# A change to a kernel

A Trainium2 kernel in Tile. Each change is traced through the code before it is run; then its result is given, and at the end why.

## The inputs

From the reference program:

~~~python
D_MODEL = 1024
BATCH = 1
SEQ = 1024
DEPTH = 2
N_META = 16
RMS_EPS = 1e-6
D_FF = 4 * D_MODEL
N_EVEN = (DEPTH + 1) // 2
N_ODD = DEPTH // 2
RWKV_HEAD = 64
RWKV_WIDTH = D_MODEL // 2
RWKV_HEADS = RWKV_WIDTH // RWKV_HEAD
DECAY_RANK = 64
ICLR_RANK = 64
GATE_RANK = 128
GN_EPS = RWKV_HEAD * 1e-5
POOL_WIDTH = D_MODEL - RWKV_WIDTH
POOL_WINDOWS = (2, 4, 8, 16)
POOL_GROUPS = len(POOL_WINDOWS)
POOL_GROUP_W = POOL_WIDTH // POOL_GROUPS
SHIFT_WIDTH = 3 * RWKV_WIDTH + DECAY_RANK + ICLR_RANK + GATE_RANK
EVEN_IN = SHIFT_WIDTH + POOL_WIDTH
RWKV_SPLITS = (RWKV_WIDTH, 2 * RWKV_WIDTH, 3 * RWKV_WIDTH,
               3 * RWKV_WIDTH + DECAY_RANK, 3 * RWKV_WIDTH + DECAY_RANK + ICLR_RANK)
DIFF_HEADS = 8
DIFF_HEAD = D_MODEL // (2 * DIFF_HEADS)
DIFF_IN = 3 * D_MODEL
SUBLN_EPS = 1e-5
ROPE_THETA = 10000.0
Q_BLOCK = 128
kernel_name = 'hybrid_rwkv7_pool_diffattn'
_drawn_inputs = setup_inputs
def setup_inputs(seed: int = 0) -> dict:
    key = jax.random.key(seed)
    ks = jax.random.split(key, 24)
    nrm = lambda i, shape, s: jax.random.normal(ks[i], shape, jnp.float32) * s
    RW = RWKV_WIDTH
    return {
        'x': nrm(0, (BATCH, SEQ, D_MODEL), 1.0),
        'meta': nrm(1, (N_META, D_MODEL), 1.0),
        'norm_g': 1.0 + nrm(2, (DEPTH, 4, D_MODEL), 0.1),
        'mlp_w1': nrm(3, (DEPTH, D_MODEL, D_FF), D_MODEL ** -0.5),
        'mlp_w2': nrm(4, (DEPTH, D_FF, D_MODEL), D_FF ** -0.5),
        'ev_w_in': nrm(5, (N_EVEN, D_MODEL, EVEN_IN), D_MODEL ** -0.5),
        'ev_mu': jax.random.uniform(ks[6], (N_EVEN, SHIFT_WIDTH), jnp.float32),
        'ev_w0': jax.random.uniform(ks[7], (N_EVEN, RW), jnp.float32, -4.0, 1.0),
        'ev_w_up': nrm(8, (N_EVEN, DECAY_RANK, RW), 0.5 * DECAY_RANK ** -0.5),
        'ev_a0': nrm(9, (N_EVEN, RW), 0.1),
        'ev_a_up': nrm(10, (N_EVEN, ICLR_RANK, RW), ICLR_RANK ** -0.5),
        'ev_g_up': nrm(11, (N_EVEN, GATE_RANK, RW), GATE_RANK ** -0.5),
        'ev_k_k': 0.85 + nrm(12, (N_EVEN, RW), 0.05),
        'ev_k_a': 1.0 + nrm(13, (N_EVEN, RW), 0.05),
        'ev_r_k': nrm(14, (N_EVEN, RWKV_HEADS, RWKV_HEAD), 0.1),
        'ev_ln_w': 1.0 + nrm(15, (N_EVEN, RW), 0.1),
        'ev_ln_b': nrm(16, (N_EVEN, RW), 0.02),
        'ev_pool_w': nrm(17, (N_EVEN, POOL_GROUPS, POOL_GROUP_W, POOL_GROUP_W), POOL_GROUP_W ** -0.5),
        'ev_pool_scale': 1.0 + nrm(18, (N_EVEN, POOL_WIDTH), 0.1),
        'ev_w_out': nrm(19, (N_EVEN, D_MODEL, D_MODEL), D_MODEL ** -0.5),
        'od_w_in': nrm(20, (N_ODD, D_MODEL, DIFF_IN), D_MODEL ** -0.5),
        'od_lambda': nrm(21, (N_ODD, 4, DIFF_HEAD), 0.1),
        'od_subln_w': 1.0 + nrm(22, (N_ODD, 2 * DIFF_HEAD), 0.1),
        'od_w_out': nrm(23, (N_ODD, D_MODEL, D_MODEL), D_MODEL ** -0.5),
    }
def setup_inputs(seed=0):
    import zlib
    import numpy as np
    out = dict(_drawn_inputs(seed))
    spreads = {}
    factors = {'ev_w_up': 3.534, 'ev_a0': 3.536, 'ev_k_k': 5.806, 'ev_ln_b': 4.498}
    for name, (base, spread) in spreads.items():
        noise = np.random.default_rng([zlib.crc32(name.encode()), seed]).standard_normal(out[name].shape)
        drawn = base * np.exp(spread * noise) if base else spread * noise
        out[name] = __import__('jax').numpy.asarray(drawn.astype(out[name].dtype))
    for name, factor in factors.items():
        out[name] = (out[name] * factor).astype(out[name].dtype)
    return out
~~~

## The kernel

This version passes the check below. Parts that the changes do not touch are left out, as marked.

~~~python
import contextlib
import itertools
import math
import concourse.bass as bass
from concourse import mybir
F32 = mybir.dt.float32
F32R = mybir.dt.float32r
AF = mybir.ActivationFunctionType
ALU = mybir.AluOpType
PSUM = bass.MemoryType.PSUM
DRAM = bass.MemoryType.DRAM
P = 128
T = 1040
NM = 16
KT = 8
CH = ((0, 348), (348, 346), (694, 346))
QS = (tuple((260 * q, 260) for q in range(4)), tuple((16 + 256 * q, 256) for q in range(4)))
CW = 348
PAD = 48
TP = 1088
C = 64
NCH = 17
PARTS = ((0, 5), (5, 9), (9, 13), (13, 17))
C_G = 0
C_MU = 64
C_W0 = 78
C_A0 = 82
C_KK = 86
C_KA = 90
C_RK = 94
C_LNW = 98
C_LNB = 102
C_PS = 106
C_SUB = 110
NPAR = 111
K_ID = 0
K_ONE = 128
K_CAU = 260
K_EPS = 256
NCON = 388
EPS = (1e-6, 1e-5, 1e-36, C * 1e-5)
B_BLK = 0
B_MA = 128
B_MB = 256
B_M4 = 448
B_ML = 576
B_CEN = 704
B_EYE = 768
B_RM = 832
# ... lines 50 to 56 stand in the diff
class Later:
    def __init__(self, f):
        self.f = f
    def __getitem__(self, k):
        return Later(lambda: self.f()[k])
    def __call__(self):
        return self.f()
class Flow:
    def __init__(self, tc):
        self.tc, self.log = tc, []
        self.tasks, self.wrote, self.read = [], {}, {}
        self.fine, self.begin, self.given = False, {}, {}
    def add(self, eng, cost, fn, r, w, port=False, size=0, tail=0.0):
        deps = set()
        for x in r:
            if x in self.wrote:
                deps.add(self.wrote[x])
        for x in w:
            deps |= self.read.get(x, set())
            if x in self.wrote:
                deps.add(self.wrote[x])
        i = self.push(eng, cost, fn, deps, port, size, tail)
        for x in r:
            self.read.setdefault(x, set()).add(i)
        for x in w:
            self.wrote[x] = i
            self.read[x] = set()
    def push(self, eng, cost, fn, deps, port=False, size=0, tail=0.0):
        self.tasks.append((eng, cost, fn, deps, port, size, tail))
        return len(self.tasks) - 1
    def pe(self, cost, fn, r=(), w=()):
        self.add("PE", cost, fn, r, w)
    def act(self, n, fn, r=(), w=(), k=1, tail=0.0):
        self.add("ACT", n / 1200 + .12 * k, fn, r, w, tail=tail)
    def dve(self, n, fn, r=(), w=(), k=1, ps=False, tail=0.0):
        self.add("DVE", n / 960 + (.13 if ps else .09) * k, fn, r, w, not ps, tail=tail)
    def dma(self, fn, size, r=(), w=(), eng="SP"):
        self.add(eng, .42, fn, r, w, False, size)
    def order(self):
        T = self.tasks
        succ = [[] for _ in T]
        for i, t in enumerate(T):
            for d in t[3]:
                succ[d].append(i)
        delay = lambda e, same: (AFTER[e][same] if self.fine else 0.0 if same else .3)
        span = [t[1] + (2.2 + t[5] / 350e3 if t[5] else delay(t[0], False)) for t in T]
        rank = [0.0] * len(T)
        for i in range(len(T) - 1, -1, -1):
            rank[i] = span[i] + max([rank[j] for j in succ[i]], default=T[i][6])
        left = [len(t[3]) for t in T]
        ready = [self.given.get(i, 0.0) for i in range(len(T))]
        free = {**dict.fromkeys(("PE", "ACT", "DVE", "POOL", "SP"), 0.0), **self.begin}
        cand = {e: [] for e in free}
        port = bus = 0.0
        for i in range(len(T)):
            if not left[i]:
                cand[T[i][0]].append(i)
        out = []
        while len(out) < len(T):
            best = None
            for e, c in cand.items():
                if not c:
                    continue
                at = [max(free[e], ready[i], port if T[i][4] else 0.0) for i in c]
                lo = min(at)
                i = max((i for i, a in zip(c, at) if a <= lo + 1e-9), key=lambda i: rank[i])
                if best is None or lo < best[0]:
                    best = lo, e, i
            lo, e, i = best
            cand[e].remove(i)
            cost, shared, size = T[i][1], T[i][4], T[i][5]
            end = lo + cost
            free[e] = end
            if shared:
                port = end
            if size:
                bus = max(bus, end) + size / 350e3
                end = bus + 2.0
            out.append(i)
            self.log.append((lo, end, free[e], i))
            for j in succ[i]:
                left[j] -= 1
# ... lines 139 to 163 left out
class Recorder:
# ... lines 165 to 170 left out
    def group(self, whole=False):
# ... lines 172 to 174 left out
        if calls:
            w = [x for c in calls for x in c[4]]
            self.keep(calls[0][0], sum(c[1] for c in calls), [c[2] for c in calls], [x for c in calls for x in c[3]], [x.tensor[:] for x in w[:1]] if whole else w, False, 0)
# ... lines 178 to 216 left out
    def call(self, eng, op, args, kw):
# ... lines 218 to 242 left out
        elif eng == "ACT":
# ... lines 244 to 249 left out
            cost += sum(.09 for k in ("scale", "bias") if hasattr(kw.get(k), "ap"))
# ... lines 251 to 280 left out
class Trunk:
    def __init__(self, tc, A):
# ... lines 283 to 293 left out
        self.first = {}
# ... lines 295 to 326 left out
    def mm3(self, ps, ws, xs, first=True, last=True):
        nc = self.nc
        n = len(ws)
        for i, ((wh, wl), (xh, xl)) in enumerate(zip(ws, xs)):
            with self.group():
                nc.tensor.matmul(ps, wh, xh, start=(first and i == 0), stop=False)
# ... lines 333 to 340 left out
        W = self.quarters[0][1]
        return [self.opa[2 * c + k // 4][:, W * x:W * x + W] for x in (k % 4 * 2, k % 4 * 2 + 1)]
    def split(self, src, W, pair, lo_eng=None):
# ... lines 344 to 354 left out
    def sumsq(self, acc, src, W, k, tag="sq"):
        nc = self.nc
        sq = self.tmp(tag, 4 if tag == "sq" else 3)
        nc.scalar.activation(sq[:, :W], src, AF.Square)
        if k % 2 == 0:
            self.sq_even[tag] = sq
        else:
            (nc.gpsimd if k in () else nc.vector).tensor_tensor(sq[:, :W], sq[:, :W], self.sq_even[tag][:, :W], op=ALU.add)
        if k % 2 == 1 and k >= 2:
            self.sum_up(acc, W, k - 1)
        if k % 2:
            self.sq_pair = sq
        if k == KT - 1:
            self.sq_last = (acc, W, sq)
    def sum_up(self, acc, W, k):
        self.nc.tensor.matmul(acc, self.con[:, K_ONE:K_ONE + P], self.sq_pair[:, :W], start=k <= 2, stop=False)
    def flush(self):
        if self.sq_last:
            acc, W, sq = self.sq_last
            self.sq_last = None
            self.nc.tensor.matmul(acc, self.con[:, K_ONE:K_ONE + P], sq[:, :W], start=False, stop=True)
# ... lines 376 to 396 left out
    def rsqrt(self, ps, n, eps, y, t):
# ... lines 398 to 400 left out
        nc.scalar.activation(t, y, AF.Square)
# ... lines 402 to 422 left out
    def entry(self, hsrc, first):
        nc = self.nc
        hn, hv = [], []
        for c, (t0, W) in enumerate(self.ch):
# ... lines 427 to 430 left out
            if c == 0:
                ws = [self.weights(self.A["w_in"][mt], lo=nc.vector) for mt, _ in first]
# ... lines 433 to 438 left out
        def back(c):
            for (mt, out), w in zip(first, ws):
                self.project_c(mt, w, hn, c, out)
        for c, (t0, W) in enumerate(self.ch):
# ... lines 443 to 450 left out
    def early(self, xs, wsrc, part, nk, ne):
# ... lines 452 to 480 left out
    def late(self, l, xs, part, hin, hmid, hout, pre, rsb):
        nc, tc, A = self.nc, self.tc, self.A
        tt, stt = nc.vector.tensor_tensor, nc.vector.scalar_tensor_tensor
# ... lines 484 to 494 left out
        small = lambda i, dt: rp.tile([P, NH], dt, tag=f"tt{i}", name=self.nm("tt"))
        def later(make, dt, n):
            made = {}
            def get(i):
                if i not in made:
                    made[i] = make(i, dt)
                return made[i]
            return [Later(lambda i=i: get(i)) for i in range(n)]
        def use(x):
            return x() if isinstance(x, Later) else x
        self.opb += [rp.tile([P, 4 * NH], F32R, name=self.nm("opb")) for _ in range(6 - len(self.opb))]
        R = self.R + [rp.tile([P, 2, 1024], F32, name="raw")]
        WP, opa, opb = self.WP, self.opa, self.opb
        if rsb is None:
            rsb = rp.tile([P, 2 * NH], F32, name="rsb")
        S = [rp.tile([P, NH], F32, name=f"ss{i}") for i in (0, 1)]
        TT = [small(i, F32) for i in range(3)]
        temps = list(TT)
        H = [big(i, F32) for i in (0, 1)]
        AC = [rp.tile([P, KT, NH], F32, name=f"ac{i}") for i in (0, 1)]
        PS = [pp.tile([P, NS, 512], F32, name=f"bank{i}") for i in range(NB)]
        rs = [rsb[:, NH * h:NH * h + NH] for h in (0, 1)]
        ones = self.con[:, K_ONE:K_ONE + P]
        flat = lambda t: t.rearrange("p k t -> p (k t)")
        sv = (lambda t: t.rearrange("p (s t) -> p s t", s=2)) if NS == 2 else (lambda t: t)
        self.bank, self.cell, self.sqt = -1, -1, 0
        held = set()
        marks = sorted({0, NH, 2 * NH} | {NH // 2, NH + NH // 2} | {x for t0, W in chunks + ends for x in (t0 - off, t0 - off + W)})
        cells = list(zip(marks, marks[1:]))
        def bank():
            while True:
                self.bank = (self.bank + 1) % NB
                b = self.bank
                if not held & {(b, s) for s in range(NS)}:
                    break
            return (PS[b][:, :, :SUB] if NS == 2 else PS[b][:, 0]), [("P", b, s) for s in range(NS)]
        def half(n, last=False):
            while True:
                self.cell = (self.cell + 1) % 8
                b, s = self.cell // NS, self.cell % NS
                if (b, s) not in held and (not last or b == NB - 1):
                    break
            return PS[b][:, s, :n], [("P", b, s)]
        def nC(e, mt, u, v):
            return [("A", e, mt, a) for a, b in cells if a < v and b > u]
        def nA(e, k):
            return nC(e, k // 2, k % 2 * NH, k % 2 * NH + NH)
        def nM(h, k, u=0, v=NH):
            o = k % 2 * NH
            return nC(h, k // 2, o + u, o + v)
        def nH(i):
            return [("H", i, k) for k in range(4)]
        xcut = sorted({CW * i for i in range(7)} | {NH // 2 * k for k in range(9)} | {512 * k for k in range(5)})
        def nX(x, u, v):
            return [("X", x, a) for a in xcut[:-1] if u <= a < v]
        def nO(o, k):
            return nX(OP[o], NH * k, NH * k + NH)
        def nO4(o):
            return nX(OP[o], 0, 4 * NH)
        def nhx(i, x):
            return nX(("A", i // 3), (i % 3 * 2 + x) * CW, (i % 3 * 2 + x) * CW + CW)
        def nxq(c, k):
            u = k % 4 * NH
            return nX(("A", 2 * c + k // 4), u, u + NH)
        OP = ((("A", 0), ("B", 5), ("A", 3), ("B", 4), ("A", 1), ("B", 0), ("A", 2), ("B", 1), ("A", 6), ("B", 2), ("A", 5), ("B", 3), ("A", 4), ("A", 7)),
              (("A", 0), ("B", 5), ("A", 1), ("A", 3), ("A", 5), ("B", 0), ("A", 6), ("B", 1), ("A", 7), ("B", 2), ("B", 3), ("B", 4), ("A", 2), ("A", 4)))[l]
        eighth = (8, 0)[l]
        O = [{"A": opa, "B": opb}[a][i][:, :4 * NH].rearrange("p (k t) -> p k t", k=4) for a, i in OP]
        m = AC
        F = Flow(tc)
        F.fine = True
        n = self.lw_n
        rl = [[("L", i, 0), ("L", i, 1)] + [c for b, a in self.lw_at[i] for c in nX(("B", b), 0, 4 * NH)] for i in range(len(n))]
        for i in range(len(n)):
            hi, lo = self.lw(i)
            if True:
                z = ("R", i % 4 // 2, i % 2)
                raw = R[i % 4 // 2][:, i % 2, :n[i]]
                if i > 1:
                    F.dma(lambda raw=raw, i=i: nc.sync.dma_start(raw, self.lw_src(l, i)), n[i] * 512, w=[z])
                F.act(n[i], lambda raw=raw, hi=hi: nc.scalar.copy(hi, raw), r=[z], w=[("L", i, 0)])
                F.dve(n[i], lambda raw=raw, hi=hi, lo=lo: tt(lo, raw, hi.bitcast(F32), op=ALU.subtract), r=[z, ("L", i, 0)], w=[("L", i, 1)])
            if i < 2:
                F.dma(lambda h=i: nc.sync.dma_start(m[h][:, :ne], self.rows(part, off + NH * h, NH)), ne * P * 4 * NH, w=sum((nM(i, k) for k in range(ne)), []))
        def square(srcs, dst, n, rd, first, out):
            if first:
                F.act(n, lambda: nc.scalar.activation(dst, srcs, AF.Square), r=rd, w=out)
                return
            i = self.sqt % 2
            self.sqt += 1
            sq = temps[i][:, :n]
            F.act(n, lambda: nc.scalar.activation(use(sq), srcs, AF.Square), r=rd, w=[("T", i)])
            F.dve(n, lambda: tt(dst, dst, use(sq), op=ALU.add), r=[("T", i)] + out, w=out)
        def mms(parts, r, names, start=True):
            def go():
                for ps, ws, xs, n in parts:
                    for i, ((wh, wl), (xh, xl)) in enumerate(zip(ws, xs)):
                        for j, (x, y) in enumerate(((wh, xh), (wl, xh), (wh, xl))):
                            nc.tensor.matmul(ps, use(x), use(y), start=start and i == j == 0, stop=i == len(ws) - 1 and j == 2, skip_group_check=not start)
            F.pe(sum(3 * len(ws) * (n / 2400 + .014) for ps, ws, xs, n in parts), go, r=r + ([] if start else names), w=names)
        def hold(b):
            held.update(x[1:] for x in b[1])
            return b
        def free_up(b):
            held.difference_update(x[1:] for x in b[1])
        def summed(acc, src, n, rd, k):
            i = self.sqt % 2
            self.sqt += 1
            sq = temps[i][:, :n]
            F.act(n, lambda: nc.scalar.activation(use(sq), src, AF.Square), r=rd, w=[("T", i)])
            row_sum(acc[0], acc[1], sq, [("T", i)], n, k == 0, k == KT - 1)
        def tiles(c):
            W = NH // 2
            h, u = c // 2, c % 2 * W
            x = xs[c]
            for k in range(KT):
                ps, np_ = half(W)
                if k < ne:
                    mms([(ps, [(hi[:, k * P:(k + 1) * P], lo[:, k * P:(k + 1) * P]) for hi, lo in (self.lw(0), self.lw(1))], x[6:], W)],
                        rl[0] + rl[1] + nxq(c, 6) + nxq(c, 7), np_)
                else:
                    mms([(ps, self.wslices(self.lw(k - ne + 2), KT), x, W)], rl[k - ne + 2] + [z for q in range(KT) for z in nxq(c, q)], np_)
                mk, nm = m[h][:, k, u:u + W], nM(h, k, u, u + W)
                if k < ne:
                    F.dve(W, lambda mk=mk, ps=ps: tt(mk, mk, ps, op=ALU.add), r=np_ + nm, w=nm, ps=True)
                else:
                    F.act(W, lambda mk=mk, ps=ps: nc.scalar.copy(mk, ps), r=np_ + nm, w=nm)
                if c % 2:
                    square(m[h][:, k], S[h], NH, nM(h, k), k == 0, [("S", h)])
        def row_sum(acc, names, src, rd, n, first=True, last=True):
            def go():
                if len(acc.shape) == 3:
                    for s in range(2):
                        nc.tensor.matmul(acc[:, s], ones, use(src)[:, SUB * s:SUB * s + SUB], start=first, stop=last)
                else:
                    nc.tensor.matmul(acc, ones, use(src), start=first, stop=last)
            F.pe(2 * n / 1200 + .03, go, r=rd + ([] if first else names), w=names)
        def rsqrt(acc, names, n, y0, t0, ny, nt):
            vw = sv if len(acc.shape) == 3 else (lambda t: t)
            def a():
                y, t = vw(use(y0)), vw(use(t0))
                nc.scalar.activation(y, acc, AF.Ln, scale=1.0 / 1024, bias=self.con[:, K_EPS:K_EPS + 1])
                nc.scalar.activation(y, y, AF.Exp, scale=-0.5)
                nc.scalar.activation(t, y, AF.Square)
            def v():
                y, t = vw(use(y0)), vw(use(t0))
                stt(t, acc, 1e-6 * 1024, t, op0=ALU.add, op1=ALU.mult)
                stt(y, t, -3.0 * 1024, y, op0=ALU.add, op1=ALU.mult)
            F.act(3 * n, a, r=names, w=[ny, nt], k=3)
            F.dve(2 * n, v, r=names + [ny, nt], w=[ny, nt], k=2)
        def hk_loads(h):
            for q in (0, 1):
                F.dma(lambda q=q: nc.sync.dma_start(H[q], self.rows(hin, off + NH * h, NH)[:, 4 * q:4 * q + 4]), P * 16 * NH, w=nH(q))
        def scale(h):
            acc, names = bank()
            row_sum(acc, names, S[h], [("S", h)], NH)
            rsqrt(acc, names, NH, TT[2], TT[1], ("T", 2), ("T", 1))
        def norms(h):
            y = TT[2]
            rows = self.rows(hmid, off + NH * h, NH)
            acc, names = hold(bank())
            for k in range(KT):
                mk, q, nm = m[h][:, k], k // 4, nM(h, k)
                F.dve(NH, lambda mk=mk, k=k: stt(mk, mk, self.gcol(l, 1, k), y, op0=ALU.mult, op1=ALU.mult), r=nm + [("T", 2)], w=nm)
                F.dve(NH, lambda mk=mk, k=k, q=q: tt(mk, mk, H[q][:, k % 4], op=ALU.add), r=nm + [("H", q, k % 4)], w=nm)
                i = k % 2
                F.act(NH, lambda mk=mk, i=i: nc.scalar.activation(TT[i], mk, AF.Square), r=nm, w=[("T", i)])
                row_sum(acc, names, TT[i], [("T", i)], NH, k == 0, k == KT - 1)
                if k % 4 == 3:
                    F.dma(lambda k=k: nc.sync.dma_start(rows[:, k - 3:k + 1], m[h][:, k - 3:k + 1]), P * 16 * NH, r=sum((nM(h, i) for i in range(k - 3, k + 1)), []), w=[("mid", h, q)])
            rsqrt(acc, names, NH, rs[h], TT[1], ("rs", h), ("T", 1))
            free_up((acc, names))
        def one(i, src, n, rd):
            t, z, claim = WS[i]
            F.act(n, lambda: nc.scalar.copy(use(t[0][:, :n]), src), r=rd, w=[z[0]] + claim)
            F.dve(n, lambda: tt(use(t[1][:, :n]), src, use(t[0][:, :n]).bitcast(F32), op=ALU.subtract), r=rd + [z[0]], w=[z[1]])
# ... lines 671 to 687 left out
        def base(p, q, h):
# ... lines 689 to 694 left out
            return (hi, lo), sum(nh + nl, [])
        def cut(p, src, rd, scale=None):
            (hi, lo), (nh, nl) = operand(p)
            wh, wl = sum(nh, []), sum(nl, [])
            if scale is None:
                F.act(4 * NH, lambda: nc.scalar.copy(hi, use(src)), r=rd, w=wh)
                F.dve(4 * NH, lambda: tt(lo, use(src), hi.bitcast(F32), op=ALU.subtract), r=rd + wh, w=wl)
            else:
                F.act(4 * NH, lambda: nc.scalar.activation(flat(hi), flat(src), AF.Copy, scale=scale), r=rd, w=wh)
                F.dve(4 * NH, lambda: stt(flat(lo), flat(src), scale, flat(hi).bitcast(F32), op0=ALU.mult, op1=ALU.subtract), r=rd + wh, w=wl)
# ... lines 705 to 721 left out
        def keep():
            for j in (14, 15):
                raw, r = raw_load(w1[j])
                for e in (0, 1):
                    for i in (0, 1):
# ... lines 727 to 732 left out
                        F.dve(512, lambda hi=hi, lo=lo, src=src: tt(lo, src, hi.bitcast(F32), op=ALU.subtract), r=z + nh, w=nl)
                        kept[j, i, e] = (hi, lo), nh + nl
        def plain(h, x):
            for j in (14, 15):
# ... lines 737 to 740 left out
                for i in (0, 1):
                    (ps, np_), c = bs[i], S[i]
                    F.dve(NH, lambda ps=ps, c=c: stt(sv(c), ps, 0.0, sv(rs[h]), op0=ALU.min, op1=ALU.mult), r=np_ + [("rs", h)], w=[("S", i)], ps=True)
                    F.act(NH, lambda c=c: nc.scalar.activation(c, c, AF.Square), r=[("S", i)], w=[("S", i)])
# ... lines 745 to 772 left out
        def weight(i, raw, r, n):
# ... lines 774 to 776 left out
            if i == 1:
                F.dve(n, lambda: tt(s0, a[1, 0], a[1, 1], op=ALU.add), r=r1, w=[("S", 0)])
                F.dve(n, lambda: tt(s1, s0, a[0, 0], op=ALU.subtract), r=r0 + [("S", 0)], w=[("S", 1)])
                F.dve(n, lambda: tt(a[1, 0], a[0, 0], a[1, 0], op=ALU.subtract), r=r0 + r1, w=r1)
            if i == 3:
                F.dve(n, lambda: tt(s1, a[0, 1], s1, op=ALU.subtract), r=r0 + [("S", 1)], w=[("S", 1)])
            src, rd = {1: (a[0, 0], r0), 6: (s1, [("S", 1)]), 5: (s0, [("S", 0)]), 2: (a[0, 1], r0),
                       7: (a[1, 0], r1), 3: (s1, [("S", 1)]), 4: (a[1, 1], r1)}[i]
            return one(slot(), src, n, rd)
        order = (1, 6, 2, 7, 5, 4, 3)
        chain = {1: "X", 2: "X", 6: "Y", 7: "Y", 4: "Y", 5: "Z", 3: "Z"}
        for j in range(14):
# ... lines 789 to 798 left out
            def add(x, z):
                first = x not in done
                done.add(x)
                o, nm = sl[x], nA(e, c[x])
                F.dve(NH, lambda q=bk[z][0], y=p1 if first else o: tt(sv(o), q, sv(y), op=ALU.add), r=bk[z][1] + ([n1] if first else nm), w=nm, ps=True)
                return not first
            def sub(o, x, y):
                F.dve(NH, lambda v=ev: tt(v[:, o], v[:, x], v[:, y], op=ALU.subtract), r=nA(e, x) + nA(e, y), w=nA(e, o))
            for i in (1, 2, 5, 6, 3, 7, 4) if j == 0 else order:
                w = weight(i, raw, r, 512)
                z = chain[i]
# ... lines 810 to 812 left out
                elif i == 2:
                    F.dve(NH, lambda o=sl[11], q=bk["X"][0]: stt(sv(o), q, 0.0, sv(rs[0]), op0=ALU.min, op1=ALU.mult), r=bk["X"][1] + [("rs", 0)], w=nA(e, 0), ps=True)
                    F.act(NH, lambda o=sl[11]: nc.scalar.activation(o, o, AF.Square), r=nA(e, 0), w=nA(e, 0))
                elif i in (6, 3):
                    if add(12, z):
                        F.dve(NH, lambda o=sl[12]: stt(o, o, 0.0, rs[1], op0=ALU.min, op1=ALU.mult), r=nA(e, 7) + [("rs", 1)], w=nA(e, 7))
                        F.act(NH, lambda o=sl[12]: nc.scalar.activation(o, o, AF.Square), r=nA(e, 7), w=nA(e, 7))
# ... lines 820 to 825 left out
            F.act(2 * NH, lambda both=both: nc.scalar.activation(both, both, AF.Square), r=nb, w=nb)
# ... lines 827 to 830 left out
            F.dma(lambda ev=ev, j=j: nc.sync.dma_start(hidd[j], ev[:, 0:7]), P * 28 * NH, r=sum((nA(e, x) for x in range(7)), []), w=[("hid", j)])
# ... lines 832 to 841 left out
        for b in range(4):
            nk = 4 if b < 3 else 2
            for q, i in enumerate(order):
                p = place[was[q]]
                st, z = H3[q % 2], nH(q % 2)
                F.dma(lambda st=st, b=b, i=i, nk=nk: nc.sync.dma_start(use(st[:, :nk]), hidd[4 * b:4 * b + nk, :, place[i]].rearrange("j p t -> p j t")),
# ... lines 848 to 850 left out
                else:
                    o = O[2 * p]
                    no = [nO(2 * p, k) for k in range(4)]
                    B[i] = (o[:, :2], o[:, 2:]), sum(no, [])
                    F.act(2 * NH, lambda o=o, st=st: nc.scalar.copy(o[:, :2], use(st[:, :2])), r=z, w=no[0] + no[1])
                    F.dve(2 * NH, lambda o=o, st=st: tt(o[:, 2:], use(st[:, :2]), o[:, :2].bitcast(F32), op=ALU.subtract), r=z + no[0] + no[1], w=no[2] + no[3])
            for mp in range(4):
                raw, r = raw_load(w2[b, mp])
                bk = {x: bank() for x in "XYZ"}
                def add(cs, z, first=False):
                    for x, y in cs:
                        d, nd, (q, nq) = at(2 * mp + x, y), na(2 * mp + x, y), bk[z]
                        if first:
                            F.act(NH, lambda d=d, q=q: nc.scalar.copy(sv(d), q), r=nq, w=nd)
                        else:
                            F.dve(NH, lambda d=d, q=q: tt(sv(d), q, sv(d), op=ALU.add), r=nq + nd, w=nd, ps=True)
                for i in order:
                    w = weight(i, raw, r, P * nk)
                    product(bk[chain[i]], w, B[i], nk, i in (1, 6, 5))
                    add({1: ((0, 1), (1, 0), (1, 1)), 6: ((0, 1),), 5: ((1, 1),), 2: ((0, 0),), 7: ((1, 1),), 3: ((0, 1),), 4: ((1, 0),)}[i],
                        chain[i], b == 0 and i in (1, 2))
        free = [2 * place[was[q]] + 1 for q in range(7)] + [eighth]
        cw, cx = [], []
        for mp in range(4):
            r = self.nraw % 2
            self.nraw += 1
            raw = R[r][:, :, :512]
            nr = [("R", r, 0), ("R", r, 1)]
            for i in (0, 1):
                F.dma(lambda raw=raw, i=i, mp=mp: nc.sync.dma_start(raw[:, i].rearrange("p (h n) -> p h n", h=2),
                      w2[3, mp].rearrange("p (m h k n) -> p m h (k n)", m=2, h=2, k=4)[:, i, :, 256:]), P * 2048, w=[nr[i]])
            if mp % 2 == 0:
                cw.append([O[free[mp]], O[free[mp + 1]]])
            s0 = mp % 2 * 2
            hi, lo = [t[:, s0:s0 + 2, :512] for t in cw[mp // 2]]
            nh, nl = [[c for k in (0, 1) for c in nO(free[mp // 2 * 2 + x], s0 + k)] for x in (0, 1)]
            F.act(1024, lambda hi=hi, raw=raw: nc.scalar.copy(hi, raw), r=nr, w=nh)
            F.dve(1024, lambda hi=hi, lo=lo, raw=raw: tt(lo, raw, hi.bitcast(F32), op=ALU.subtract), r=nr + nh, w=nl)
        for x in (0, 1):
            st, z = H3[x], nH(x)
            F.dma(lambda st=st, x=x: nc.sync.dma_start(use(st), hidd[14 + x, :, 0:4]), P * 16 * NH, r=[("hid", 14 + x, i) for i in range(4)], w=z)
            hi, lo = O[free[4 + 2 * x]], O[free[5 + 2 * x]]
            nh, nl = [nO4(free[4 + 2 * x + y]) for y in (0, 1)]
            F.act(4 * NH, lambda hi=hi, st=st: nc.scalar.copy(hi, use(st)), r=z, w=nh)
            F.dve(4 * NH, lambda hi=hi, lo=lo, st=st: tt(lo, use(st), hi.bitcast(F32), op=ALU.subtract), r=z + nh, w=nl)
            cx.append(((hi, lo), nh + nl))
        wide_x = lambda t, e, u, v: t.rearrange("p (e h) t -> p e (h t)", e=2)[:, e, u:v]
        chunk = lambda mt, u, v: acc[mt // 4].rearrange("p (m h) t -> p m (h t)", h=2)[:, mt % 4, u:v]
        def down(q):
            t0, W = ends[q]
            u, v = t0 - off, t0 - off + W
            run, nrun = S[q % 2][:, :W], [("S", q % 2)]
            for mt in range(KT):
                ps, np_ = half(W)
                wh, wl = [t[:, mt % 4] for t in cw[mt // 4]]
                rw = nO(free[mt // 4 * 2], mt % 4) + nO(free[mt // 4 * 2 + 1], mt % 4)
                ws, x = [], []
                for e in (0, 1):
                    for kk in (0, 1):
                        s = slice(e * 256 + kk * P, e * 256 + kk * P + P)
                        ws.append((wh[:, s], wl[:, s]))
                        x.append([wide_x(t, e, u, v) for t in cx[kk][0]])
                mms([(ps, ws, x, W)], rw + cx[0][1] + cx[1][1], np_)
                d, nd = chunk(mt, u, v), nC(mt // 4, mt % 4, u, v)
                F.dve(W, lambda d=d, p=ps: tt(d, p, d, op=ALU.add), r=np_ + nd, w=nd, ps=True)
                square(d, run, W, nd, mt == 0, nrun)
            a = self.sums[q] = hold(half(W, q == len(ends) - 1))
            row_sum(*a, run, nrun, W)
        def finish(q):
            t0, W = ends[q]
            u, v = t0 - off, t0 - off + W
            for x in (0, 1):
                F.dma(lambda x=x: nc.sync.dma_start(use(H3[x][:, :, :W]), self.rows(hmid, t0, W)[:, 4 * x:4 * x + 4]), P * 16 * W, w=nH(x))
            a, names = self.sums[q]
            y, t, ny, nt = TT[2][:, :W], T3[1][:, :W], ("T", 2), ("T", 1)
            if q == len(ends) - 1:
                y, t, ny, nt = S[1 - q % 2][:, :W], S[q % 2][:, :W], ("S", 1 - q % 2), ("S", q % 2)
            rsqrt(a, names, W, y, t, ny, nt)
            free_up(self.sums[q])
            rows = self.rows(hout, t0 - off, W)
            for k in range(KT):
                d, nd = chunk(k, u, v), nC(k // 4, k % 4, u, v)
                F.dve(W, lambda d=d, k=k: stt(d, d, self.gcol(l, 3, k), y, op0=ALU.mult, op1=ALU.mult), r=nd + [ny], w=nd)
                F.dve(W, lambda d=d, k=k: tt(d, d, use(H3[k // 4][:, k % 4, :W]), op=ALU.add), r=nd + [("H", k // 4, k % 4)], w=nd)
                if k % 2:
                    src = acc[k // 4].rearrange("p (m h) t -> p m (h t)", h=2)[:, (k - 1) % 4:k % 4 + 1, u:v]
                    other = k % 4 == 3 if l else q > 0
                    F.dma(lambda src=src, k=k, other=other: (nc.scalar if other else nc.sync).dma_start(rows[:, k - 1:k + 1], src), P * 8 * W,
                          r=nC((k - 1) // 4, (k - 1) % 4, u, v) + nd, w=[("out", q, k)], eng="ACT" if other else "SP")
        if l:
            for q in range(4):
                down(q)
                finish(q)
            F.run()
            stack.close()
            pre.close()
            return None
        def squares(q):
            t0, W = ends[q]
            out = rsb[:, t0:t0 + W]
            if q < 1:
                a = hold(half(W))
                for k in range(KT):
                    summed(a, chunk(k, t0, t0 + W), W, nC(k // 4, k % 4, t0, t0 + W), k)
                rsqrt(a[0], a[1], W, out, T3[1][:, :W], ("sum", q), ("T", 1))
                free_up(a)
                return
            for k in range(KT):
                square(chunk(k, t0, t0 + W), out, W, nC(k // 4, k % 4, t0, t0 + W), k == 0, [("sum", q)])
        def normed(c):
            t0, W = ends[c]
            for k in range(KT):
                d, nd = chunk(k, t0, t0 + W), nC(k // 4, k % 4, t0, t0 + W)
                hi, lo = [x[:, :W] for x in hn[c][k]]
                F.act(W, lambda d=d, k=k, hi=hi: nc.scalar.activation(hi, d, AF.Copy, scale=self.gcol(1, 0, k)), r=nd, w=nhx(KT * c + k, 0), tail=40 - 10 * c)
                F.dve(W, lambda d=d, k=k, hi=hi, lo=lo: stt(lo, d, self.gcol(1, 0, k), hi.bitcast(F32), op0=ALU.mult, op1=ALU.subtract), r=nd + nhx(KT * c + k, 0), w=nhx(KT * c + k, 1), tail=40 - 10 * c)
        for i, wt in enumerate((8, 0)):
            F.dma(lambda i=i, wt=wt: nc.sync.dma_start(R[0][:, i], A["w_qkv"][wt]), P * 4096, w=[("R", 0, i)])
        hi, lo = [w.rearrange("p a b -> p (a b)") for w in WP[:2]]
        nh, nl = [[("W", i, 0), ("W", i, 1)] for i in (0, 1)]
        F.act(1024, lambda: nc.scalar.copy(hi, R[0][:, 0]), r=[("R", 0, 0)], w=nh, tail=40)
        F.dve(1024, lambda: tt(lo, R[0][:, 0], hi.bitcast(F32), op=ALU.subtract), r=[("R", 0, 0)] + nh, w=nl, tail=40)
        F.act(1024, lambda: nc.scalar.copy(WP[2].rearrange("p a b -> p (a b)"), R[0][:, 1]), r=[("R", 0, 1)], w=[("W", 2, 0), ("W", 2, 1)], tail=38)
        hn = [[self.hx(KT * c + k) for k in range(KT)] for c in range(3)]
        down(0)
        for c in range(3):
            if c < 2:
                down(c + 1)
            finish(c)
            squares(c)
            normed(c)
        F.run()
        stack.close()
        pre.close()
        return hn
    def project(self, mt, hn):
        w = self.weights(self.A["w_in"][mt], lo=self.nc.vector)
        for c in range(3):
            self.project_c(mt, w, hn, c, None)
            if c == 2:
                yield
    def project_c(self, mt, w, hn, c, out):
        nc = self.nc
        t0, W = self.ch[c]
        ps = self.psum()
        self.mm3(ps[:, :W], self.wslices(w, KT), [(h[:, :W], lo[:, :W]) for h, lo in hn[c]])
        e = PAD + 1 + t0
        off = 0 if c else PAD
        x = None
        if out is not None:
            dst = out[:, e:e + W]
        else:
            x = self.yp.tile([P, PAD + CW], F32, tag="yt", name=self.nm("yt"), bufs=2)
            if off:
                nc.gpsimd.memset(x[:, :off], 0.0)
            x = x[:, :off + W]
            dst = x[:, off:]
        shifted = mt < 12
        if shifted:
            y = self.yp.tile([P, 1 + CW], F32, tag="ys", name=self.nm("ys"), bufs=2)
            if c:
                nc.gpsimd.tensor_copy(y[:, 0:1], self.ylast[mt])
            else:
                nc.gpsimd.memset(y[:, 0:1], 0.0)
            self.ylast[mt] = y[:, W:W + 1]
            dst = y[:, 1:W + 1]
        if c < 3:
            nc.vector.tensor_tensor(dst, ps[:, :W], self.rse[:, t0:t0 + W], op=ALU.mult)
        else:
            nc.scalar.copy(dst, ps[:, :W])
        if shifted:
            z = x[:, off:]
            nc.scalar.activation(z, y[:, 1:W + 1], AF.Copy, scale=self.cmu[:, mt:mt + 1])
            nc.vector.scalar_tensor_tensor(z, y[:, :W], self.par[:, C_MU + mt:C_MU + mt + 1], z, op0=ALU.mult, op1=ALU.add)
        if x is not None:
            self.ysq.dma_start(self.yd[mt, :, e - off:e + W], x)
    def shift(self, y, mt, w, out, tmp):
        nc = self.nc
        nc.vector.tensor_tensor(tmp, y[:, :w], y[:, 1:w + 1], op=ALU.subtract)
        nc.vector.scalar_tensor_tensor(out, tmp, self.par[:, C_MU + mt:C_MU + mt + 1], y[:, 1:w + 1], op0=ALU.mult, op1=ALU.add)
    def yload(self, mt, a, b):
        y = self.yp.tile([P, 320], F32, tag="yl", name=self.nm("yl"), bufs=6)
        self.ylq.dma_start(y[:, :b - a], self.yd[mt, :, a + 1:b + 1])
        return y
    def lora(self, ly):
        tc, nc, A = self.tc, self.nc, self.A
        e5 = -0.5 * math.exp(-0.5)
        with tc.tile_pool(name="lp", bufs=1) as lp:
            lw = lp.tile([P, 1536], F32, name="lw")
            nc.sync.dma_start(lw, A["lw"])
            nc.sync.dma_start(self.pwt, A["pool_w"])
            nc.sync.dma_start(self.conb, A["conb"])
# ... lines 1043 to 1078 left out
    def rwkv_tiles(self):
# ... lines 1080 to 1092 left out
        self.dst = [one([P, NCH, 32], f"dst{i}") for i in (0, 1)]
        for t in self.zb + self.gb + self.mk + self.dst:
            nc.gpsimd.memset(t, 0.0)
        for t in self.dst:
# ... lines 1097 to 1104 left out
    def prep(self, p):
        def load(c0, c1):
# ... lines 1107 to 1114 left out
        nxt = load(*PARTS[0])
        for i, (c0, c1) in enumerate(PARTS):
            ys, la = nxt
            bo = self.pp.tile([P, 320], F32, tag="bo", name=self.nm("bo"), bufs=2)
            for g0 in range(c0, c1, 2):
                yield from self.prep_group(p, g0, min(2, c1 - g0), (g0 - c0) * C, ys, la, bo)
                if g0 == c0 and i + 1 < len(PARTS):
                    nxt = load(*PARTS[i + 1])
# ... lines 1123 to 1125 left out
    def prep_group(self, p, g0, m, e, ys, la, bo):
# ... lines 1127 to 1146 left out
        nc.scalar.activation(sr[:, 0], k, AF.Square, scale=col(C_KK))
# ... lines 1148 to 1196 left out
    def invert(self, p):
# ... lines 1198 to 1244 left out
        ds = self.dst[p % 2]
# ... lines 1246 to 1255 left out
    def chain(self, p):
# ... lines 1257 to 1259 left out
        S = None
        ds = self.ds[p]
        for f0, f1 in ((0, 1), (1, 5), (5, 9), (9, 13), (13, 17)):
            ob = self.ops_.tile([P, 2, 4 * C], F32, tag="o", name=self.nm("ob"))
            for g0 in range(f0, f1, 2):
# ... lines 1265 to 1297 left out
                for i in range(n):
# ... lines 1299 to 1305 left out
                    if gi + 1 < NCH:
# ... lines 1307 to 1311 left out
                        S = cp.tile([P, P], F32, tag="S", name=self.nm("S"), bufs=2)
# ... lines 1313 to 1320 left out
            bon, gg, sq, rs = [ft() for _ in range(4)]
            self.finq.dma_start(bon, self.bond[p, :, a:b])
            self.finq.dma_start(gg, self.gd[p, :, a - PAD:b - PAD])
            nc.scalar.activation(sq, o, AF.Square)
            nc.tensor.matmul(ob[:, 1, :w], cb[:, B_BLK:B_BLK + P], sq, start=True, stop=True)
            self.rsqrt(ob[:, 1, :w], C, C * 1e-5, rs, sq)
            d = sq
# ... lines 1328 to 1342 left out
        for t0, W in self.ch:
# ... lines 1344 to 1377 left out
    def mixer0(self):
# ... lines 1379 to 1388 left out
        with tc.tile_pool(name="yp", bufs=4) as self.yp:
# ... lines 1390 to 1397 left out
            self.rse = self.yp.tile([P, sum(W for _, W in CH[:3])], F32, name="rse", bufs=1)
# ... lines 1399 to 1430 left out
            with tc.tile_pool(name="dps", bufs=2, space=PSUM, reuse_waits="tile") as self.dps, \
# ... lines 1432 to 1441 left out
                def proj(*ms):
# ... lines 1443 to 1448 left out
                for _ in proj(*(4, 0, 8)[1:]):
                    pass
                xs = [[] for _ in self.quarters]
                rest = self.early(xs, A["wo_0"], part, 6, 6)
                make = {"prep": self.prep, "invert": self.invert, "chain": self.chain, "proj": lambda a: proj(*a), "pool": lambda a: pools(*a),
                        "load": lambda a: self.loads(xs, self.ozd, a, 0, 4), "early": lambda n: itertools.islice(rest, n)}
                stage = lambda items: self.braid([(make[kind](arg), rate) for kind, arg, rate in items])
                for items in PLAN:
# ... lines 1457 to 1473 left out
    def mixer1(self, hn):
# ... lines 1475 to 1478 left out
        with tc.tile_pool(name="dps", bufs=2, space=PSUM, reuse_waits="tile") as dps, \
             tc.tile_pool(name="sps", bufs=2, space=PSUM, reuse_waits="tile") as sps, \
# ... lines 1481 to 1484 left out
            rec.flow.begin = {"DVE": LAG[3], "ACT": LAG[3] - 3}
            for c in (1, 2):
                rec.coming += [(x.tensor.name, rec.region(x), LAG[c - 1]) for pair in hn[c] for x in pair]
                rec.coming.append((self.rsa.tensor.name, rec.region(self.rsa[:, CH[c][0]:CH[c][0] + CH[c][1]]), LAG[2]))
# ... lines 1489 to 1517 left out
            early = self.early(xs, A["wo_1"], part, 6, 5)
            load = lambda k: [0 for _ in self.loads(xs, self.o1d, (k,), NM, 2)]
            fill = [lambda k=k: load(k) for k in range(6)] + [lambda: next(early)] * (4 * 5)
            fill.insert(max(len(fill) - 9, 6), lambda: load(6))
            qkv, first = self.attn_in(0, hn)
            for i in [0, 5, 1, 6, 10, 11, 2, 7, 3, 4, 12, 8, 9, 13, 14, 15]:
                first[i]()
# ... lines 1525 to 1552 left out
    def attn_in(self, h, hn):
        nc, ep, cs = self.nc, self.ep, self.cs
        res, w, tl = {}, {}, {}
        if h == 0:
            for nme in "kq":
                w[nme] = self.weights(self.A["w_qkv"][8 if nme == "k" else 0])
                self.first[nme] = self.sps.tile([P, 1024], F32, tag="s", name=self.nm("s"))
        def rows(nme, c):
# ... lines 1561 to 1567 left out
            if h == 0 and c < 2:
                ps = self.first[nme][:, c * 512:c * 512 + 512]
# ... lines 1570 to 1634 left out
        if h == 0:
            for c in (0, 1):
                for nme in "kq":
                    project(nme, c, self.first[nme][:, c * 512:c * 512 + 512], NM if nme == "q" and c == 0 else 0)
# ... lines 1639 to 1644 left out
    def attn_block(self, h, i, qkv):
# ... lines 1646 to 1650 left out
        S = []
# ... lines 1652 to 1700 left out
    def attn(self, h, qkv, nxt):
# ... lines 1702 to 1716 left out
        def tail(g):
# ... lines 1718 to 1745 left out
        def square(half):
            sqs[half] = sb()
            nc.scalar.activation(sqs[half], ov[half], AF.Square)
            o = sb()
            nc.vector.tensor_copy(o, ov[half])
            ov[half] = o
# ... lines 1752 to 1774 left out
        for g in range(4):
            ts = [lambda j=j, g=g: flip(g, j) for j in range(0, 2 * g + 2, 2)] + [lambda g=g: tail(g)]
# ... lines 1777 to 1791 left out
            if g % 2:
                steps.append(lambda g=g: square(g // 2))
# ... lines 1794 to 1908 left out
~~~

## The check

Each version is built for the chip and then run in the instruction-level simulator with its race detector on. The run must end, and the outputs must be finite and agree with the reference within bounds. A version can fail by a data race, a semaphore race, a deadlock, NaN or inf, wrong values, a read of memory that it has not written, or a refusal by the build. The simulator fills memory that was never written with NaN and refuses most reads of bytes that still belong to an earlier tile. Tile gives a tile its slot at its first write; tiles of one tag take their slots in the order in which the code first writes them, while other ready work may be reordered; a deadlock over slots is found when the kernel is built.

## Change 1, to the kernel above

~~~diff
--- before.py
+++ after.py
@@ -50,7 +50,7 @@
 B_IC = 1152
 B_M16 = 1216
 NCONB = 1344
-PLAN = ((('prep', 0, 3), ('proj', (9, 5, 1), 1)), (('invert', 0, 1), ('prep', 1, 1), ('proj', (3, 6, 14, 2, 10), 1)), (('chain', 0, 1), ('invert', 1, 1), ('prep', 2, 1), ('proj', (15, 7, 11), 1), ('pool', (0, 1), 1)), (('invert', 2, 1), ('chain', 1, 1), ('prep', 3, 1), ('proj', (16, 17), 3), ('pool', (2, 3), 1), ('load', (0, 1), 2)), (('load', (2, 3, 4, 5), 18),), (('early', 8, 4), ('invert', 3, 3), ('chain', 2, 1)), (('early', 24, 1), ('chain', 3, 2)))
+PLAN = ((('prep', 0, 3), ('proj', (9, 5, 1), 1)), (('invert', 0, 1), ('prep', 1, 1), ('proj', (6, 2, 10), 1)), (('chain', 0, 1), ('invert', 1, 1), ('prep', 2, 1), ('proj', (3, 7, 11, 14, 15), 1), ('pool', (0, 1), 1)), (('invert', 2, 1), ('chain', 1, 1), ('prep', 3, 1), ('proj', (16, 17), 3), ('pool', (2, 3), 1), ('load', (0, 1), 2)), (('load', (2, 3, 4, 5), 18),), (('early', 8, 4), ('invert', 3, 3), ('chain', 2, 1)), (('early', 24, 1), ('chain', 3, 2)))
 LW = ((768, 768, 1024, 1024), (640, 640, 1024, 1024, 1024))
 LAG = (12.5, 25.0, 31.0, 31.0)
 AFTER = {"PE": (.25, 0.0), "ACT": (.17, .13), "DVE": (.11, .12), "POOL": (.08, .05), "SP": (.1, 0.0)}
~~~

### Trace

1. The diff has one hunk, which alters only the `PLAN` tuple. In its second stage, `('proj', (3, 6, 14, 2, 10), 1)` becomes `('proj', (6, 2, 10), 1)`. In its third, `('proj', (15, 7, 11), 1)` becomes `('proj', (3, 7, 11, 14, 15), 1)`. Tiles 3 and 14 move one stage later, and tile 15 goes from first to last. This touches the order in which rows of `self.yd` are written, the rotation of tags `yt` and `ys`, the PSUM tile from `self.psum()`, and `self.ylast`. No shape, bank, semaphore or pool size changes.

2. Which row each tile supplies. SHIFT_WIDTH = 3·512 + 64 + 64 + 128 = 1792 = 14 tiles of 128. Tiles 0–3 are r, 4–7 k, 8–11 v and 12–13 the low-rank inputs. EVEN_IN = 2304 = 18 tiles, so 14–17 are the four pool groups of width 128. Pair p of `prep` therefore wants 0+p, 4+p and 8+p, and pool group g wants 14+g.

3. Are the `prep` inputs still written in time? Pair 0 takes 4 from the entry, and 0 and 8 from `proj(*(4, 0, 8)[1:])`, drained before the plan. Pair 1 runs in stage two; 9, 5 and 1 are in stage one. Pair 2 runs in stage three; 6, 2 and 10 are all still in stage two. Pair 3 runs in stage four; 3, 7 and 11 are all in stage three, and `for items in PLAN:` takes stages in turn. Moving 3 is harmless for `prep`.

4. Does the new order disturb the rotating buffers? `project_c` allocates `yt` and, for shifted tiles, `ys`, both `bufs=2`, and each is filled and drained inside the call. The one value that crosses calls is `self.ylast[mt] = y[:, W:W + 1]`, read on the next chunk of the same mt. `project` runs c = 0, 1, 2 with no yield until `if c == 2: yield`, so chunk c+1 of that tile reads the previous `ys` while two slots exist. Tile 14 fails `shifted = mt < 12` and uses no `ys`. This place is sound for any order of mt.

5. Is row 14 of `yd` written before the pool reads it? The writer is `self.ysq.dma_start(self.yd[mt, :, e - off:e + W], x)` with mt = 14. Before the change it sat in stage two, complete in trace order before stage three began. Now stage three holds chain 0, invert 1, prep 2, proj (3, 7, 11, 14, 15) and pool (0, 1), handed to `self.braid` with rates all 1.

6. Running that stage by hand, reading rate 1 as one step per turn. Each proj step traces one whole mt, since `project` yields once after c == 2. Turn 1: mt 3 is traced, then the first step of the pool. Turn 2: mt 7. Turn 3: mt 11. Turn 4: mt 14, all three chunks. Turn 5: mt 15. Group 0 begins in turn 1, three turns ahead of the write of row 14. In the old plan turn 1 had row 14 complete and row 15 traced just before the pool's first step. The bodies of `braid`, `proj` and `pools` are left out, so the exact step of the load is not visible.

7. Does Tile repair a read traced too early? It tracks dependencies by access history in trace order. A `self.ylq.dma_start(y[:, :b - a], self.yd[mt, :, a + 1:b + 1])` traced first has no writer to wait on; the later store merely waits for that load. The two are ordered, so no race results, but in the wrong direction. The load fetches bytes of row 14 never written, which the simulator holds as NaN.

8. Stage four as a comparison: `('proj', (16, 17), 3)` beside `('pool', (2, 3), 1)`. At three proj steps per turn, both 16 and 17 are traced before the first pool step. That fits the rule that nothing but trace order delivers pool rows in time. Row 15 in stage three, now fifth, may also come late for group 1, depending on the number of steps in group 0.

9. Weighing: prep inputs and tags hold; the pool of group 0 appears to load row 14 before its projection. The load reads NaN, and if that got through, the window sums would carry it to the mixer's output. Tile orders the accesses, so a race or deadlock is not expected. The forecast is NaN met on the way, with a reported unwritten read the nearest alternative. The chief uncertainty is the unseen stepping of `braid` and `pools`.

Verdict before the run: it produces NaN or inf (chance of passing: 13 in 100).

### Result

The version produced NaN or inf.

~~~text
NonfiniteError: yd_106 has 46592 nan elements, 100%
~~~

## Why change 1 failed

Another version passed the same check. Against the failing version:

~~~diff
--- before.py
+++ after.py
@@ -50,9 +50,9 @@
 B_IC = 1152
 B_M16 = 1216
 NCONB = 1344
-PLAN = ((('prep', 0, 3), ('proj', (9, 5, 1), 1)), (('invert', 0, 1), ('prep', 1, 1), ('proj', (6, 2, 10), 1)), (('chain', 0, 1), ('invert', 1, 1), ('prep', 2, 1), ('proj', (3, 7, 11, 14, 15), 1), ('pool', (0, 1), 1)), (('invert', 2, 1), ('chain', 1, 1), ('prep', 3, 1), ('proj', (16, 17), 3), ('pool', (2, 3), 1), ('load', (0, 1), 2)), (('load', (2, 3, 4, 5), 18),), (('early', 8, 4), ('invert', 3, 3), ('chain', 2, 1)), (('early', 24, 1), ('chain', 3, 2)))
+PLAN = ((('prep', 0, 3), ('proj', (9, 5, 1), 1)), (('invert', 0, 1), ('prep', 1, 1), ('proj', (3, 6, 14, 2, 10), 1)), (('chain', 0, 1), ('invert', 1, 1), ('prep', 2, 1), ('proj', (15, 7, 11), 1), ('pool', (0, 1), 1)), (('invert', 2, 1), ('chain', 1, 1), ('prep', 3, 1), ('proj', (16, 17), 3), ('pool', (2, 3), 1), ('load', (0, 1), 2)), (('load', (2, 3, 4, 5), 18),), (('early', 8, 4), ('invert', 3, 3), ('chain', 2, 1)), (('early', 24, 1), ('chain', 3, 2)))
 LW = ((768, 768, 1024, 1024), (640, 640, 1024, 1024, 1024))
-LAG = (12.5, 25.0, 31.0, 31.0)
+LAG = (12.5, 28.0, 26.0, 30.0)
 AFTER = {"PE": (.25, 0.0), "ACT": (.17, .13), "DVE": (.11, .12), "POOL": (.08, .05), "SP": (.1, 0.0)}
 class Later:
     def __init__(self, f):
@@ -576,15 +576,15 @@
                 F.dve(n[i], lambda raw=raw, hi=hi, lo=lo: tt(lo, raw, hi.bitcast(F32), op=ALU.subtract), r=[z, ("L", i, 0)], w=[("L", i, 1)])
             if i < 2:
                 F.dma(lambda h=i: nc.sync.dma_start(m[h][:, :ne], self.rows(part, off + NH * h, NH)), ne * P * 4 * NH, w=sum((nM(i, k) for k in range(ne)), []))
-        def square(srcs, dst, n, rd, first, out):
+        def square(srcs, dst, n, rd, first, out, tail=0.0):
             if first:
-                F.act(n, lambda: nc.scalar.activation(dst, srcs, AF.Square), r=rd, w=out)
+                F.act(n, lambda: nc.scalar.activation(dst, srcs, AF.Square), r=rd, w=out, tail=tail)
                 return
             i = self.sqt % 2
             self.sqt += 1
             sq = temps[i][:, :n]
             F.act(n, lambda: nc.scalar.activation(use(sq), srcs, AF.Square), r=rd, w=[("T", i)])
-            F.dve(n, lambda: tt(dst, dst, use(sq), op=ALU.add), r=[("T", i)] + out, w=out)
+            F.dve(n, lambda: tt(dst, dst, use(sq), op=ALU.add), r=[("T", i)] + out, w=out, tail=tail)
         def mms(parts, r, names, start=True):
             def go():
                 for ps, ws, xs, n in parts:
@@ -956,7 +956,7 @@
                 free_up(a)
                 return
             for k in range(KT):
-                square(chunk(k, t0, t0 + W), out, W, nC(k // 4, k % 4, t0, t0 + W), k == 0, [("sum", q)])
+                square(chunk(k, t0, t0 + W), out, W, nC(k // 4, k % 4, t0, t0 + W), k == 0, [("sum", q)], 25 - q)
         def normed(c):
             t0, W = ends[c]
             for k in range(KT):
~~~

The message's 46592 elements are 128 × 364, and 364 = 348 + 16: the first entry of `CH` plus a halo equal to the largest of `POOL_WINDOWS`. That points to a pool read of one chunk-0 block of `yd`. At 100% NaN, nothing in that block had been written.

Rows 14 to 17 of `yd` are the pool groups; `project_c` writes them through `self.ysq.dma_start(self.yd[mt, :, e - off:e + W], x)`. The failing `PLAN` puts 14 and 15 last in `('proj', (3, 7, 11, 14, 15), 1)`, braided with `('pool', (0, 1), 1)` at the same rate, so a pool load is traced before the store of its row. Tile builds dependencies in trace order: the load finds no writer, and the later store waits for it instead. The message names no row; 14 is likely, 15 possible.

The repair's `PLAN` restores 14 to the earlier stage and 15 to the front of `('proj', (15, 7, 11), 1)`. This cures the order rather than silencing the check.

The rule comes from the Tile notes (access history) and the code; the NaN fill only makes it visible. A chip would be harmed: by the code's order the load would take whatever bytes DRAM held. That was not run.

The trace in hindsight. The forecast was right, by the right cause. Steps 5 to 7 decided it: row 14 moved into the stage that reads it, and a read traced first has no writer to wait on.

False: step 7 takes "self.ylq.dma_start(y[:, :b - a], self.yd[mt, :, a + 1:b + 1])" as the pool's load; that `y` is 320 columns wide, and the failing read has 364.

Steps 6 and 8 rest on a guessed stepping of the left-out `braid` and `pools`. The result settles that some pool row was read too early, not the turn. Step 9's spread to the mixer's output is not shown: the message names `yd` itself. Step 8's second doubt, row 15 late for group 1, stays open here; the passing version traces 15 first.

To carry over. When a change moves producers between stages of an interleaved schedule, list for each moved producer the consumers in its new stage, and check that its store is traced before their first load: under Tile, a DRAM read traced first gets no wait on the later write.
